# Transformer layer with MLA and MoBA attention and 32 routed experts

A Trainium2 kernel in Tile, and a series of changes to it. Each change is traced through the code, then its result is given.

The kernel runs one layer over 512 tokens: normalised projections, two attention branches, a gated mix, the output projection and a mixture of 32 experts taken as 16 pairs. For a pair, 128 rows (two experts of 64 slots) are gathered, transposed, put through `gate_up`, `act_T` and `down_products`, and then returned to the residual `x2`. Most pairs return through one-hot matmuls in `combine`; the pairs in `VIA` store their rows in the DRAM tile `yd`, from which `take_slots` gathers them by token. PSUM is split after attention into `gp` (two banks), `yp` (two) and `mp` (four), and expert weights rotate through SBUF slots chosen by `new_w`. PE and Pool keep program order in `experts`, dependences between accesses of a tile become semaphore waits, except between two PE instructions, which get queue order only, and `after` adds explicit edges.

## The inputs

The reference program's inputs, by name, type and shape:

~~~text
x: float32 [1, 512, 1024]
attn_norm: float32 [1, 1024]
w_in: float32 [1, 1024, 4640]
q_norm: float32 [1, 768]
w_uq: float32 [1, 768, 768]
kv_norm: float32 [1, 256]
w_ukv: float32 [1, 256, 1024]
w_o_mla: float32 [1, 512, 1024]
w_o_moba: float32 [1, 512, 1024]
w_out: float32 [1, 1024, 1024]
ffn_norm: float32 [1, 1024]
w_router_group: float32 [1, 1024, 4]
b_router_group: float32 [1, 4]
w_router_expert: float32 [1, 4, 1024, 8]
b_router_expert: float32 [1, 4, 8]
w_exp_gate: float32 [1, 32, 1024, 256]
w_exp_up: float32 [1, 32, 1024, 256]
w_exp_down: float32 [1, 32, 256, 1024]
final_norm: float32 [1024]
~~~

## The kernel

This version passes the check below. Parts that the changes do not touch are left out, as marked.

~~~python
import math
from contextlib import ExitStack
import numpy as np
import concourse.bass as bass
import concourse.tile as tile
from concourse import mybir
from concourse.masks import make_identity
F32 = mybir.dt.float32
F32R = mybir.dt.float32r
BF16 = mybir.dt.bfloat16
F16 = mybir.dt.float16
I32 = mybir.dt.int32
U32 = mybir.dt.uint32
AF = mybir.ActivationFunctionType
ALU = mybir.AluOpType
AX = mybir.AxisListType
PSUM = bass.MemoryType.PSUM
P = 128
T = 512
NT = T // P
D = 1024
KD = D // P
QL, KVL, KR = 768, 256, 32
CC = QL + KVL + KR
H = 8
EPS = 1e-6
NEG = -1e30
NE = 32
NH = 20
VIA = (1, 3, 5, 7, 9)
class Layer:
    def __init__(self, ctx, tc, io):
        self.ctx, self.tc, self.nc, self.io = ctx, tc, tc.nc, io
    def evac_split(self, hi, lo, ps):
        nc = self.nc
        nc.scalar.copy(hi, ps)
        return nc.vector.tensor_tensor(lo, ps, hi.bitcast(F32), ALU.subtract)
    def load_raw(self, src, shape):
        raw = self.wp.tile([P, *shape], F32, name="wraw", tag="wraw")
        self.last_raw = self.nc.sync.dma_start(raw, src)
        return raw
    def split(self, raw, gain=None):
        nc = self.nc
        hi = self.wp.tile(list(raw.shape), F32R, name="whi", tag="whi")
        lo = self.wp.tile(list(raw.shape), F32R, name="wlo", tag="wlo")
# ... lines 46 to 56 left out
    def load_split(self, src, shape, gain=None):
        return self.split(self.load_raw(src, shape), gain)
    def half(self, name, dt=F32, shape=(2048,)):
        return self.big.tile([P] + list(shape), dt, name=name, tag="big")
    def ktiles(self, name, dt=F32, n=2):
        hs = [self.half(name, dt, (4, T)) for _ in range(n)]
        return hs
    def proj(self, w, groups, act_hi, act_lo, ncols, evac, gain):
        nc = self.nc
        ps = [self.acc.tile([P, 512], F32, name="pacc", tag="acc") for _ in range(NT)]
# ... lines 67 to 83 left out
    def rope(self, dst, src, cc, ss, nh, half, f, tmp=None):
        nc = self.nc
        r = 2 * half
        t1, t2 = tmp or (self.rw.tile([P, nh, r], F32, name=n, tag=n, bufs=1) for n in ("rope1", "rope2"))
        def mul(o, a, b):
            b = b.unsqueeze(1).to_broadcast([P, nh, b.shape[1]])
            if f is None:
                nc.vector.tensor_tensor(o, a, b, ALU.mult)
            else:
                nc.vector.scalar_tensor_tensor(o, a, f, b, ALU.mult, ALU.mult)
# ... lines 94 to 99 left out
    def setup(self):
        nc, tc, ctx, io = self.nc, self.tc, self.ctx, self.io
        self.const = ctx.enter_context(tc.tile_pool(name="const", bufs=1, side="left"))
        self.small = ctx.enter_context(tc.tile_pool(name="small", bufs=1, side="left"))
        self.big = ctx.enter_context(tc.tile_pool(name="big", bufs=16, side="left"))
        c = self.const
        self.ident = c.tile([P, P], F32, name="ident")
        make_identity(nc, self.ident)
        self.mhalf = c.tile([P, 1], F32, name="mhalf")
        nc.gpsimd.memset(self.mhalf, -0.5)
        self.eps = c.tile([P, 1], F32, name="eps")
        c.tile([P, 16], F32, name="pad")
        nc.gpsimd.memset(self.eps, EPS * D)
    def load_consts(self):
        nc, io, c = self.nc, self.io, self.rw
        self.mask = c.tile([P, T], BF16, name="mask", bufs=1)
        self.after(nc.gpsimd.dma_start(self.mask, io["mask"]), self.started)
        self.rt = c.tile([P, NT, 96], F32, name="ropet", bufs=1)
        self.load_late(self.rt, io["rope"].rearrange("(t p) c -> p t c", p=P))
        self.ccA = [self.rt[:, t, 0:32] for t in range(NT)]
        self.ssA = [self.rt[:, t, 32:64] for t in range(NT)]
        self.ccB = [self.rt[:, t, 64:80] for t in range(NT)]
        self.ssB = [self.rt[:, t, 80:96] for t in range(NT)]
    def normed_T(self):
# ... lines 124 to 131 left out
        warm = self.mp.tile([P, 512], F32, name="ptr", tag="m")
        for i in range(12):
            nc.tensor.transpose(warm[:, 0:P], self.ident, self.ident)
        E = mybir.EngineType
# ... lines 136 to 160 left out
    def norm_factor(self, r, x, junk, n):
        nc = self.nc
        nc.scalar.activation(junk, x, AF.Square, accum_out=r)
        self.norm_power(r, n)
    def norm_power(self, r, n):
        nc = self.nc
        nc.gpsimd.tensor_scalar(r, r, 1.0 / n, EPS, ALU.mult, ALU.add)
        nc.gpsimd.tensor_tensor(r, r, self.mhalf, ALU.pow)
    def transpose_split(self, src, nblk, dst, k0, t):
        nc = self.nc
        g = 0
        while g < nblk:
            n = min(4 - (k0 + g) % 4, nblk - g)
            ps = self.mp.tile([P, 512], F32, name="ptr", tag="m")
# ... lines 175 to 181 left out
    def w_in_view(self, c0, nc_):
        w = self.io["w_in"][0]
        def v(k0, nk):
            return w[k0 * P:(k0 + nk) * P, c0:c0 + nc_].rearrange("(j p) f -> p j f", p=P)
        return v
    def mla_compress(self):
# ... lines 188 to 193 left out
        W = CC // 3
        def norm(t, a, c0, c1):
            c = craw[t // 2][:, t % 2, c0:c1]
            r = self.r[:, a, t:t + 1]
            self.norm_factor(r, c, junk[:, t % 2, c0:c1], c1 - c0)
            nc.vector.tensor_scalar(c, c, r, None, ALU.mult)
            self.transpose_split(c, (c1 - c0) // P, self.cT, c0 // P, t)
# ... lines 201 to 219 left out
        ps = self.mp.tile([P, 512], F32, name="ptr", tag="m")
# ... lines 221 to 224 left out
    def mla_qkv(self):
# ... lines 226 to 231 left out
        ps = self.mp.tile([P, 512], F32, name="ptr", tag="m")
# ... lines 233 to 240 left out
        raw = self.wp.tile([P, 2, 512], F32, name="wraw", tag="wraw")
# ... lines 242 to 244 left out
        for t in range(NT):
            ts = slice(t * P, (t + 1) * P)
            ps = self.acc.tile([P, 512], F32, name="pacc", tag="acc")
# ... lines 248 to 256 left out
        raw = self.wp.tile([P, 6, 256], F32, name="wraw", tag="wraw")
# ... lines 258 to 262 left out
        for t in range(NT):
            ts = slice(t * P, (t + 1) * P)
            ps = self.acc.tile([P, 512], F32, name="pacc", tag="acc")[:, 0:256]
# ... lines 266 to 272 left out
            pt = self.mp.tile([P, 512], F32, name="ptr", tag="m")
# ... lines 274 to 284 left out
    def load_nope(self, w, ms, nk, gain):
        n = len(ms)
        raw = self.wp.tile([P, nk, n * P], F32, name="wraw", tag="wraw")
        for k in range(nk):
            rk = raw[:, k].rearrange("p (m j c) -> p m j c", j=2, c=64)
            wk = w[:, k, 2 * ms[0]:2 * ms[0] + 2 * n].rearrange("p (m j) c -> p m j c", j=2)
            for j in range(2):
                self.nc.sync.dma_start(rk[:, :, j], wk[:, :, 1 - j, 0:64])
        return self.split(raw, gain)
    def nope(self, dst, ms, hi, lo, c_hi, c_lo):
        nc = self.nc
        for i, m in enumerate(ms):
            s = slice(i * P, (i + 1) * P)
            ps = self.acc.tile([P, 512], F32, name="pacc", tag="acc")
            n = len(c_hi)
            for k in range(n):
                nc.tensor.matmul(ps, hi[:, k, s], c_hi[k], start=k == 0, stop=False)
                nc.tensor.matmul(ps, hi[:, k, s], c_lo[k], start=False, stop=False)
                nc.tensor.matmul(ps, lo[:, k, s], c_hi[k], start=False, stop=k == n - 1)
            nc.scalar.copy(dst[1][0:64, m], ps[0:64])
            nc.vector.tensor_copy(dst[0][64:P, m], ps[64:P])
    def moba_qkv(self):
# ... lines 307 to 311 left out
        def split_T(which, t, qr):
            qf = qr.rearrange("p h c -> p (h c)")
            pt = self.mp.tile([P, 512], F32, name="ptr", tag="m")
            for m in range(4):
                nc.tensor.transpose(pt[:, m * P:(m + 1) * P], qf[:, m * P:(m + 1) * P], self.ident)
            ts = slice(t * P, (t + 1) * P)
            for h in range(2):
                own, other = (slice(64 * i, 64 * i + 64) for i in (h, 1 - h))
                src = pt[own].rearrange("p (a b) -> p a b", b=P)
                hi = (self.KB[0] if which else self.QB)[h][own, :, ts]
                lo = self.KB[1][h][own, :, ts] if which else self.QB[h][other, :, ts]
                nc.scalar.copy(hi, src)
                nc.vector.tensor_tensor(lo, src, hi.bitcast(F32), ALU.subtract)
                if which and t == NT - 1:
                    for kb in self.KB:
                        nc.scalar.dma_start(kb[h][other].bitcast(F32), kb[h][own].bitcast(F32))
        for which in range(2):
            def evac(t, ps, which=which):
                pv = ps.rearrange("p (h c) -> p h c", c=64)
                qr = self.rw.tile([P, 8, 64], F32, name="qrb", tag="rw")
                r = self.r[:, 0, t:t + 1]
                nc.scalar.mul(qr[:, :, 16:64], pv[:, :, 16:64], r)
                self.rope(qr[:, :, 0:16], pv[:, :, 0:16], self.ccB[t], self.ssB[t], 8, 8, r)
                if late:
                    split_T(*late.pop())
                late.append((which, t, qr))
            self.proj(self.w_in_view(CC + which * 512, 512), (4, 4), *self.hT, 512, evac, self.gx)
        split_T(*late.pop())
        def evac_v(t, ps):
            nc.scalar.mul(self.V[1][:, t, :], ps, self.r[:, 0, t:t + 1])
        self.proj(self.w_in_view(CC + 1024, 512), (4, 4), *self.hT, 512, evac_v, self.gx)
    def attention(self, br, pairs):
# ... lines 344 to 346 left out
        both = [self.acc.tile([P, 512], F32, name="pacc", tag="acc") for _ in range(2)] if br == 1 else None
        for m in pairs:
            O = self.op.tile([P, T], F32, name="O", tag="o")
            PT, Es = [], []
            for i in range(NT):
                n = (i + 1) * P
                qs = slice(i * P, n)
                S = both or [self.mp.tile([P, 512], F32, name="S", tag="m") for _ in range(2)]
                for h in range(2):
# ... lines 356 to 358 left out
                    N = max(n, 256)
# ... lines 360 to 362 left out
                for h in range(2):
                    E = self.rw.tile([P, n], F32, name="E", tag=f"E{i}", bufs=4)
                    mx = self.small.tile([P, 1], F32, name="mx", tag="mx", bufs=8)
                    sm = self.small.tile([P, 1], F32, name="sm", tag="sm", bufs=8)
# ... lines 367 to 372 left out
                    pt = self.mp.tile([P, 512], F32, name="ptr", tag="m")
                    for k in range(i + 1):
                        nc.tensor.transpose(pt[:, k * P:(k + 1) * P], E[:, k * P:(k + 1) * P], self.ident)
                    PT.append((nc.vector.tensor_copy if h else nc.scalar.copy)(E, pt[:, :n]))
                    Es.append((i, h, E))
            first = None
            for i, k in ((i, k) for i in range(NT) for k in range(i + 1)):
                for h in range(2):
                    hh = 2 * m + h
                    E = Es[2 * i + h][2]
                    mm = nc.tensor.matmul(O[64 * h:64 * h + 64, i * P:(i + 1) * P], self.V[br][:, k, hh * 64:(hh + 1) * 64],
                                          E[:, k * P:(k + 1) * P], start=k == 0, stop=k == i)
                    if first is None:
                        first = mm
                        for c in PT[2:]:
                            self.after(mm, c)
            self.evac_split(self.oT[br][0][:, m], self.oT[br][1][:, m], O)
    def gate_T(self, c0):
        nc = self.nc
        G = self.ktiles("gate")
        for ch in range(4):
            hi, lo = self.load_split(self.w_in_view(c0 + ch * 256, 256)(0, KD), (KD, 256), self.gx)
            for dd in range(2):
                d = ch * 2 + dd
                ds = slice(dd * P, (dd + 1) * P)
                ps = self.acc.tile([P, 512], F32, name="pacc", tag="acc")
                for k in range(KD):
# ... lines 400 to 404 left out
    def mix(self, Ga, Gb):
        nc, io = self.nc, self.io
        HT = T // 2
        self.mT = [[self.half(n, F32R, (KD, HT)) for _ in range(2)] for n in ("mThi", "mTlo")]
        for ch in range(4):
# ... lines 410 to 412 left out
            for dd in range(2):
# ... lines 414 to 416 left out
                for G, W, br in ((Ga, Wa, 0), (Gb, Wb, 1)):
# ... lines 418 to 420 left out
                    ps = self.acc.tile([P, 512], F32, name="pacc", tag="acc")
# ... lines 422 to 431 left out
    def attn_out(self):
# ... lines 433 to 437 left out
        w = io["w_out"][0].rearrange("(j p) f -> p j f", p=P)
        def mm(ps, t, k, hi, lo):
            ah, al = (self.mT[i][t // 2][:, k, (t % 2) * P:(t % 2 + 1) * P] for i in range(2))
            nc.tensor.matmul(ps, ah, hi, start=k == 0, stop=False)
            nc.tensor.matmul(ps, ah, lo, start=False, stop=False)
            nc.tensor.matmul(ps, al, hi, start=False, stop=k == KD - 1)
        def add(t, ps, cs):
            nc.vector.tensor_tensor(self.x2[t][:, cs], self.x2[t][:, cs], ps, ALU.add)
        ps = [self.acc.tile([P, 512], F32, name="pacc", tag="acc") for _ in range(NT)]
# ... lines 447 to 453 left out
        self.x2T = self.bl.tile([P, D], F32, name="x2T", tag="t4", bufs=1).rearrange("p (h c) -> p h c", h=2)
        ws = [self.load_split(w[:, :, c:c + 256], (KD, 256)) for c in (512, 768)]
        self.junk = self.bl.tile([P, D], F32, name="junk", tag="xg", bufs=1)
        self.hot = self.bl.tile([P, T], F32, name="hot", tag="S", bufs=1).rearrange("p (t s) -> p t s", s=P)
        units = [(p, t) for p in range(2) for t in range(NT)]
        lg = self.op.tile([P, T], F32, name="O", tag="o")
        self.lg = lg[:, 0:160].rearrange("p (t c) -> p t c", c=40)
        self.ix = lg[:, 160:176]
        E = mybir.EngineType
        with self.tc.manual_schedule(engines={E.PE, E.DVE, E.Activation, E.Pool}):
            R, last = {}, []
            for u in range(len(units) + 2):
# ... lines 466 to 468 left out
                if here:
                    p, t = units[u]
                    hi, lo = ws[p]
                    ps = self.acc.tile([P, 512], F32, name="pacc", tag="acc")[:, 0:256]
# ... lines 473 to 475 left out
                if end == 0:
                    self.rows_T = [self.acc.tile([P, 512], F32, name="pacc", tag="acc") for _ in range(2)]
                    self.take_rows(0, range(4))
                if u == 2:
                    nc.scalar.activation(self.small.tile([P, 1], F32, name="exp"), self.x2[0][:, 0:1], AF.Exp, scale=0.0)
# ... lines 481 to 531 left out
    def first_rows(self):
        nc = self.nc
        self.xT0 = self.new_xT()
        for g in range(2):
            self.scale_T(self.rows_T[g], self.xT0, g, 2, self.gcol)
        nc.scalar.activation(self.small.tile([P, 1], F32, name="silu"), self.mhalf, AF.Silu)
        self.xf = self.const.tile([P, NE // 2], F32, name="xf")
        self.xi = self.const.tile([P, NE // 2], I32, name="xi")
    def tokens(self):
        nc = self.nc
        self.last_slots()
        nc.vector.tensor_copy(self.xf, self.ix)
        nc.vector.tensor_scalar(self.xi, self.xf, 1024.0, None, ALU.add)
    def take_rows(self, t, blocks):
        for j in blocks:
            self.nc.tensor.matmul(self.rows_T[j // 4][:, j % 4 * P:(j % 4 + 1) * P],
                                  self.x2[t][:, j * P:(j + 1) * P], self.hot[:, t],
                                  start=j % 4 == 0 and t == 0, stop=t == NT - 1, skip_group_check=True)
    def take_weights(self):
        nc = self.nc
        ps = self.mp.tile([P, 512], F32, name="ptr", tag="m")[:, 0:NE + 1]
        for t in range(NT):
            nc.tensor.matmul(ps, self.hot[:, t], self.W[:, t], start=t == 0, stop=t == NT - 1)
        sw = self.slot_weights(0, ps, nc.vector.tensor_copy)
        nc.vector.tensor_copy(sw[:, 1:2], ps[:, NE:NE + 1])
        return sw[:, 0:1], sw[:, 1:2]
    def clean_rows(self):
        rows = self.new_rows()
        for r in rows:
            self.nc.gpsimd.memset(r, 0.0)
        return rows
    def new_rows(self):
        return (self.bl.tile([P, D], F32, name="xg", tag="xg", bufs=1),
                self.bl.tile([P, NE + 1], F32, name="wg", tag="wg", bufs=2))
    def load_late(self, dst, src):
        self.after(self.nc.sync.dma_start(dst, src), self.first_raw)
    def route_setup(self):
        nc, tc, io, c = self.nc, self.tc, self.io, self.const
        self.dram = dp = self.ctx.enter_context(tc.tile_pool(name="dram", bufs=1, space=bass.MemoryType.DRAM))
        self.x2d = dp.tile([T, D], F32, name="x2d")
        self.yd = dp.tile([len(VIA) * P, D], F32, name="yd")
        self.Wd = dp.tile([T, NE + 1], F32, name="Wd")
        self.wr = c.tile([P, KD, 40], F32, name="wr")
# ... lines 575 to 579 left out
        self.gpj = c.tile([P, KD], F32, name="gpj")
        self.load_late(self.gpj, io["ffn_norm"][0].rearrange("(p j) -> p j", p=P))
        self.gcol = gcol = c.tile([P, KD], F32, name="gcol")
        self.load_late(gcol, io["ffn_norm"][0].rearrange("(j p) -> p j", p=P))
        nc.vector.tensor_scalar(self.gpj, self.gpj, 32.0, None, ALU.mult)
        nc.vector.tensor_scalar(gcol, gcol, 32.0, None, ALU.mult)
        nc.vector.tensor_tensor(self.wr, self.wr, gcol.unsqueeze(2).to_broadcast([P, KD, 40]), ALU.mult)
        self.rb = c.tile([P, 40], F32, name="rb")
        nc.gpsimd.memset(self.rb, -3e38)
# ... lines 589 to 591 left out
        self.rc = c.tile([P, 33 + NT + NE], F32, name="rc")
        self.load_late(self.rc, io["rconst"])
        self.iota32 = self.rc[:, 0:32]
        self.slot = self.rc[:, 32:33]
        self.token = self.rc[:, 33:33 + NT]
        self.base = self.rc[:, 33 + NT:]
        self.tri = c.tile([P, 2, P], F16, name="tri")
        self.after(nc.gpsimd.dma_start(self.tri, io["tri"]), self.started)
        self.tm = c.tile([P, T], F16, name="tm")
        self.after(nc.gpsimd.dma_start(self.tm, io["tm"]), self.started)
        self.M = c.tile([P, NT, NE], F16, name="M")
        self.Mk = c.tile([P, NT, 2, NE], F32, name="Mk")
        self.place = c.tile([P, NT, 2], F32, name="place")
        self.sq = c.tile([P, 2, NT], F32, name="sq")
        self.W = c.tile([P, NT, NE + 1], F32, name="W")
        self.iotaU = c.tile([P, NE], U32, name="iotaU")
        nc.vector.tensor_copy(self.iotaU, self.iota32)
    def new_w(self):
        i = self.nw % NH
        self.nw += 1
        if i == 0:
            return self.bl.tile([P, 2048], F32, name="w", tag="w", bufs=1)
        pool, tag = {11: (self.wp, "wraw"), 12: (self.wp, "wraw"), 13: (self.wp, "whi"), 14: (self.wp, "wlo"),
                     19: (self.wp, "wlo")}.get(i, (self.big, "big"))
        return pool.tile([P, 2048], F32, name="w", tag=tag)
    def load(self, dst, src):
        d = self.nc.sync.dma_start(dst, src)
        if len(self.loads) >= 3:
            self.after(d, self.loads[-3])
        self.loads.append(d)
    def load_w(self, src, how):
        w = self.new_w()
        self.load(w, src.rearrange(how, p=P))
        return w
    def load_rows(self, src):
        w = self.new_w()
        self.load(w.rearrange("p (j f) -> p j f", j=KD), src.rearrange("(j p) f -> p j f", p=P))
        return w
    def after(self, inst, earlier):
        self.tc.add_manual_dep(_ins(inst), _ins(earlier).name,
                               mybir.DependencyInfo(mybir.DependencyClass.Sync, mybir.DependencyReason.DATA),
                               reason="loads in flight")
    def load_gu(self, q):
        io = self.io
        if q == 0:
            ws = [[self.load_rows(io[n][0, e]) for e in range(2)] for n in ("w_exp_gate", "w_exp_up")]
            return list(zip(*ws))
        ws = [[self.load_w(io[n][0, 2 * q + e], "(p j) f -> p (j f)") for e in range(2)]
              for n in ("w_exp_gate", "w_exp_up")]
        return list(zip(*ws))
    def load_d(self, q):
        if q == NE // 2 - 1:
            ws = [self.new_w() for _ in range(2)]
            for h in range(2):
                hs = slice(h * 512, h * 512 + 512)
                for e in range(2):
                    src = self.io["w_exp_down"][0, 2 * q + e].rearrange("(p j) d -> p j d", p=P)
                    self.load(ws[e].rearrange("p (j d) -> p j d", j=2)[:, :, hs], src[:, :, hs])
            return ws
        return [self.load_w(self.io["w_exp_down"][0, 2 * q + e], "(p j) d -> p (j d)") for e in range(2)]
    def row_index(self):
        return self.small.tile([P, 1], I32, name="xi", tag="xi", bufs=4)
    def gather_rows(self, xi, rows=None):
        nc = self.nc
        xg, wg = rows or self.new_rows()
        for dst, src in ((xg, self.x2d), (wg, self.Wd)):
            nc.gpsimd.indirect_dma_start(out=dst, out_offset=None, in_=src,
                                         in_offset=bass.IndirectOffsetOnAxis(ap=xi, axis=0),
                                         bounds_check=T - 1, oob_is_err=False)
        return xg, wg
    def slot_weights(self, q, wg, copy):
        sw = self.small.tile([P, 2], F32, name="sw", tag="sw", bufs=3)
        for e in range(2):
            es = slice(64 * e, 64 * e + 64)
            c = copy(sw[es, 0:1], wg[es, 2 * q + e:2 * q + e + 1])
            if q:
                self.after(c, self.acted)
        return sw
    def gathered_T(self, xg, xT, g):
        nc = self.nc
        ps = self.mp.tile([P, 512], F32, name="ptr", tag="m")
        for j in range(4):
            nc.tensor.transpose(ps[:, j * P:(j + 1) * P], xg.rearrange("s (p j) -> s j p", j=KD)[:, g * 4 + j], self.ident)
        self.scale_T(ps, xT, g, 2 * (1 - g))
    def scale_T(self, ps, xT, g, n, gain=None):
        nc = self.nc
        gains = (self.gpj if gain is None else gain)[:, g * 4:g * 4 + 4]
        for j in range(n):
            nc.scalar.mul(xT[:, g * 4 + j], ps[:, j * P:(j + 1) * P], gains[:, j:j + 1])
        nc.vector.tensor_tensor(xT[:, g * 4 + n:g * 4 + 4], ps[:, n * P:].rearrange("p (a b) -> p a b", b=P),
                                gains[:, n:4].unsqueeze(2).to_broadcast([P, 4 - n, P]), ALU.mult)
    def new_xT(self):
        return self.bl.tile([P, D], F32, name="xT", tag="t4", bufs=1).rearrange("p (a b) -> p a b", b=P)
    def gate_up(self, gu, xT, r, between):
        nc = self.nc
        GU = [self.gp.tile([P, T], F32, name=n, tag=n) for n in ("G", "U")]
        a = self.bl.tile([P, 256], F32, name="a", tag="a", bufs=1)
        ap = a.rearrange("s (j p) -> s p j", p=P)
        for i in range(2):
            for j in range(KD):
                for e in range(2):
                    es = slice(64 * e, 64 * e + 64)
                    nc.tensor.matmul(GU[i][es, 0:256], xT[:, j, es], gu[e][i][:, j * 256:(j + 1) * 256],
                                     start=j == 0, stop=j == KD - 1)
                between(i * KD + j)
            gu_p = GU[i][:, 0:256].rearrange("s (p j) -> s p j", j=2)
            if i == 0:
                nc.scalar.activation(ap, gu_p, AF.Silu, scale=r())
        nc.vector.scalar_tensor_tensor(ap, gu_p, r(), ap, ALU.mult, ALU.mult)
        return a, GU[0][:, 256:512]
    def act_T(self, a, ps):
        nc = self.nc
        for j in range(2):
            nc.tensor.transpose(ps[:, j * P:(j + 1) * P], a[:, j * P:(j + 1) * P], self.ident)
        aT = a.rearrange("p (a b) -> p a b", b=P)
        self.acted = nc.scalar.copy(aT, ps.rearrange("p (a b) -> p a b", b=P))
        return aT
    def down(self, wd, aT, sw, half):
        return self.down_split(self.down_products(wd, aT, half), sw, half)
    def down_products(self, wd, aT, half):
        nc = self.nc
        yp = self.yp.tile([P, 512], F32, name="yp", tag="y")
        for j in range(2):
            for e in range(2):
                es = slice(64 * e, 64 * e + 64)
                nc.tensor.matmul(yp[es], aT[:, j, es], wd[e][:, j * D + half * 512:j * D + half * 512 + 512],
                                 start=j == 0, stop=j == 1)
        return yp
    def down_split(self, yp, sw, half):
        nc = self.nc
        yh, yl = (self.yhl[:, (2 * half + i) * 512:(2 * half + i + 1) * 512] for i in range(2))
        nc.scalar.mul(yh, yp, sw)
        nc.vector.scalar_tensor_tensor(yl, yp, sw, yh.bitcast(F32), ALU.mult, ALU.subtract)
        return yh, yl
    def one_hot(self, xf):
        S = self.bl.tile([P, T], F32R, name="S", tag="S", bufs=1)
        self.nc.vector.tensor_scalar(S, self.tm, xf, None, ALU.is_equal)
        return S
    def combine(self, S, y, half, t):
        nc = self.nc
        hs = slice(half * 512, half * 512 + 512)
        cp = self.mp.tile([P, 512], F32, name="cp", tag="m")
        nc.tensor.matmul(cp, S[:, t * P:(t + 1) * P], y[0], start=True, stop=False)
        nc.tensor.matmul(cp, S[:, t * P:(t + 1) * P], y[1], start=False, stop=True)
        nc.vector.tensor_tensor(self.x2[t][:, hs], self.x2[t][:, hs], cp, ALU.add)
    def slot_rows(self):
        nc, c = self.nc, self.const
        rows = c.tile([P, NT, 2], F32, name="yrows")
        far = c.tile([P, NT, 2], F32, name="far")
        junk = c.tile([P, NE], F32, name="yjunk")
        for t in range(NT):
            for i in range(2):
                nc.vector.scalar_tensor_tensor(junk, self.Mk[:, t, i], 1.0, self.base, ALU.mult, ALU.mult,
                                               accum_out=rows[:, t, i:i + 1])
        nc.vector.tensor_scalar(far, self.place, 1088.5, float(1 << 20), ALU.is_gt, ALU.mult)
        nc.vector.tensor_tensor(rows, rows, self.place, ALU.add)
        self.yi = c.tile([P, NT, 2], I32, name="yi")
        nc.vector.tensor_tensor(self.yi, rows, far, ALU.add)
    def down_out(self, wd, aT, sw, q):
        nc = self.nc
        y = self.bl.tile([P, D], F32, name="y", tag="yd", bufs=2)
        for h in range(2):
            nc.scalar.mul(y[:, h * 512:h * 512 + 512], self.down_products(wd, aT, h), sw)
        i = VIA.index(q) * P
        nc.gpsimd.dma_start(self.yd[i:i + P], y)
    def take_slots(self, t, i):
        nc = self.nc
        y = self.bl.tile([P, D], F32, name="y", tag="yd", bufs=2)
        nc.gpsimd.memset(y, 0.0)
        nc.gpsimd.indirect_dma_start(out=y, out_offset=None, in_=self.yd,
                                     in_offset=bass.IndirectOffsetOnAxis(ap=self.yi[:, t, i:i + 1], axis=0),
                                     bounds_check=len(VIA) * P - 1, oob_is_err=False)
        return t, y
    def experts(self):
        nc, tc = self.nc, self.tc
        NP = NE // 2
        wgu, wd = {}, {}
        for q in range(3):
            wgu[q], wd[q] = self.load_gu(q), self.load_d(q)
        self.yhl = self.wp.tile([P, 2048], F32R, name="yhl", tag="whi")
        with tc.manual_schedule(engines={mybir.EngineType.PE, mybir.EngineType.Pool}):
            xT, sw, xg = {0: self.xT0}, {}, {}
            S, y, todo, taken = None, None, [], []
            for q in range(NP):
                if q > 0 and q + 2 < NP:
                    wgu[q + 2], wd[q + 2] = self.load_gu(q + 2), self.load_d(q + 2)
                    if q + 2 == NP - 1:
                        self.load_final()
                r = wg[:, NE:NE + 1] if q else None
                def some(n):
                    for _ in range(min(n, len(todo))):
                        self.combine(S, y[todo[0][0]], *todo[0])
                        todo.pop(0)
                def between(j):
                    if q == 0 and j == 3:
                        self.tokens()
                        xg[1] = self.gather_rows(self.xi[:, 1:2], self.rows)
                    if q == 0 and j == 5:
                        sw[0] = self.take_weights()
                    if q == 0 and j == 9:
                        self.count_blocks()
                a = self.gate_up(wgu.pop(q), xT.pop(q), lambda: r if q else sw[0][1], between)
                def next_rows():
                    xT[q + 1] = self.new_xT()
                    for g in range(2):
                        self.gathered_T(xg[q + 1][0], xT[q + 1], g)
                if q == 0:
                    next_rows()
                n = min(len(todo), 4) if VIA[0] <= q <= VIA[-1] + 1 else len(todo)
                some((n + 1) // 2 + (n > 4))
                aT = self.act_T(*a)
                if q:
                    sw[q] = [self.slot_weights(q, wg, nc.scalar.copy)[:, 0:1]]
                some(n // 2 - (n > 4))
                if 0 < q < NP - 1:
                    next_rows()
                if q + 1 < NP:
                    wg = xg.pop(q + 1)[1]
                if q + 2 < NP:
                    xg[q + 2] = self.gather_rows(self.xi[:, q + 2:q + 3])
                if q == 1:
                    self.slot_rows()
                for t, r in taken:
                    nc.vector.tensor_tensor(self.x2[t], self.x2[t], r, ALU.add)
                t = q - VIA[-1] - 1
                taken = [self.take_slots(t, i) for i in range(2)] if 0 <= t < NT else []
                dn = wd.pop(q)
                if q in VIA:
                    self.down_out(dn, aT, sw[q][0], q)
                    continue
                S = self.one_hot(self.xf[:, q:q + 1])
                y = [None, None]
                todo = [(h, t) for h in range(2) for t in range(NT)]
                if q == NP - 1:
                    self.last(S, dn, aT, sw[q][0])
                    break
                for h in range(2):
                    y[h] = self.down(dn, aT, sw[q][0], h)
    def last(self, S, dn, aT, sw):
        nc, E = self.nc, mybir.EngineType
        self.out = [self.big.tile([P, 2, D], F32, name="fin", tag="big") for _ in range(2)]
        with self.tc.manual_schedule(engines={E.DVE, E.Activation}):
            nc.scalar.mul(self.fin[:, 0], self.fin[:, 0], D ** 0.5)
            yp = [self.down_products(dn, aT, h) for h in range(2)]
            y = [self.down_split(yp[0], sw, 0), None]
            self.combine(S, y[0], 0, 0)
            y[1] = self.down_split(yp[1], sw, 1)
            for t in range(NT):
                if t + 1 < NT:
                    self.combine(S, y[0], 0, t + 1)
                self.combine(S, y[1], 1, t)
                if t == 0:
                    o = self.out[0][:, 0]
                    nc.gpsimd.tensor_tensor(o, self.x2[0], self.fin[:, 0], ALU.mult)
                self.final_factor(t)
                if t:
                    self.final_power(t)
                if t == NT - 2:
                    self.final_power(0)
            nc.scalar.mul(o, o, self.rf[0])
            nc.sync.dma_start(self.io["out"][0, 0:P, :], o)
            for t in range(1, NT):
                self.final_scale(t, 2 if t == NT - 1 else 1)
    def load_final(self):
        nc = self.nc
        self.fin = self.big.tile([P, 2, D], F32, name="fin", tag="big")
        nc.sync.dma_start(self.fin[:, 0], self.io["final_norm"].unsqueeze(0).to_broadcast([P, D]))
    def final_factor(self, t):
        nc = self.nc
        self.rf[t] = r = self.small.tile([P, 1], F32, name="rstd", tag="rstd", bufs=4)
        nc.scalar.activation(self.fin[:, 1], self.x2[t], AF.Square, accum_out=r)
        nc.scalar.activation(r, r, AF.Identity, bias=self.eps)
    def final_power(self, t):
        self.nc.gpsimd.tensor_tensor(self.rf[t], self.rf[t], self.mhalf, ALU.pow)
    def final_scale(self, t, parts=1):
        n = D // parts
        for c in range(0, D, n):
            cs = slice(c, c + n)
            o = self.out[t // 2][:, t % 2, cs]
            self.nc.vector.scalar_tensor_tensor(o, self.x2[t][:, cs], self.rf[t], self.fin[:, 0, cs], ALU.mult, ALU.mult)
            self.nc.sync.dma_start(self.io["out"][0, t * P:(t + 1) * P, cs], o)
    def count_blocks(self):
        nc, c = self.nc, self.const
        ps = self.mp.tile([P, 512], F32, name="ptr", tag="m")
        for u in range(NT):
            nc.tensor.matmul(ps[0:1, 0:NE], self.tri[:, 1, 0:1], self.M[:, u], start=u == 0, stop=u == NT - 1)
        most, nb, ge = (c.tile([1, n], F32, name=m) for m, n in (("most", 1), ("nb", 1), ("ge", NE)))
        nc.vector.tensor_reduce(most, ps[0:1, 0:NE], AX.X, ALU.max)
        nc.vector.scalar_tensor_tensor(ge, self.iota32[0:1], 64.0, most.to_broadcast([1, NE]), ALU.mult, ALU.is_lt,
                                       accum_out=nb)
        self.nblk = c.tile([1, 1], I32, name="nblk")
        nc.vector.tensor_copy(self.nblk, nb)
    def overflow(self):
        nc, tc, io, c = self.nc, self.tc, self.io, self.const
        n = nc.values_load(self.nblk, min_val=0, max_val=T // 64, skip_runtime_bounds_check_because="at most 512 tokens")
        with tc.If(n > 1):
# ... lines 888 to 891 left out
            zd = self.dram.tile([NE, T], F16, name="Zd")
            zs = self.half("zs", F16, (T,))[0:NE]
            zp = self.mp.tile([P, 512], F32, name="ptr", tag="m")[0:NE]
# ... lines 895 to 911 left out
    def overflow_pair(self, e0, ov, zb, slot, ecol, zd):
# ... lines 913 to 921 left out
        xf = self.small.tile([P, 1], F32, name="xf", tag="xf", bufs=6)
        hit = self.mp.tile([P, 512], F32, name="ptr", tag="m")
# ... lines 924 to 927 left out
        sw = self.small.tile([P, 1], F32, name="sw", tag="sw", bufs=3)
# ... lines 929 to 931 left out
        for g in range(2):
            self.gathered_T(xg, xT, g)
        aT = self.act_T(*self.gate_up([(ov[3 * e], ov[3 * e + 1]) for e in range(2)], xT, lambda: wg[:, NE:NE + 1], lambda j: None))
        S = self.one_hot(xf)
        for h in range(2):
            y = self.down([ov[2], ov[5]], aT, sw, h)
            for t in range(NT):
                self.combine(S, y, h, t)
    def run(self):
        tc, ctx = self.tc, self.ctx
        self.oT = [None, None]
        self.nw, self.loads, self.rf = 0, [], {}
        PS = dict(space=PSUM, reuse_waits="tile")
        SB = dict(reuse_waits="tile")
        ctx.enter_context(tc.tile_pool(name="edge", bufs=1, side="right")).tile([P, 24], F32, name="pad")
        self.wp = ctx.enter_context(tc.tile_pool(name="wp", bufs=2, side="right", **SB))
        with ExitStack() as a:
            self.acc = a.enter_context(tc.tile_pool(name="acc", bufs=4, **PS))
            self.mp = a.enter_context(tc.tile_pool(name="mp", bufs=3, **PS))
            self.op = a.enter_context(tc.tile_pool(name="op", bufs=1, **PS))
            with tc.tile_pool(name="rw", bufs=2, side="left", **SB) as self.rw:
                self.normed_T()
                self.load_consts()
                self.mla_compress()
                self.route_setup()
                self.mla_qkv()
                self.attention(0, range(4))
                self.moba_qkv()
                self.attention(1, range(4))
            self.bl = ctx.enter_context(tc.tile_pool(name="bl", bufs=3, side="left", **SB))
            Ga = self.gate_T(CC + 1536)
            Gb = self.gate_T(CC + 2560)
            self.mix(Ga, Gb)
            self.attn_out()
        self.gp = ctx.enter_context(tc.tile_pool(name="gp", bufs=1, **PS))
        self.yp = ctx.enter_context(tc.tile_pool(name="yp", bufs=2, **PS))
        self.mp = ctx.enter_context(tc.tile_pool(name="mp2", bufs=4, **PS))
        self.experts()
        self.overflow()
def _ins(x):
    return getattr(x, "ins", x)
class Route:
    def __init__(self, L, p, t):
        self.L, self.nc, self.p, self.t = L, L.nc, p, t
        self.x2 = L.x2[t]
        self.cols = ((0, 768), (768, D))[p]
        self.ts = slice(t * P, (t + 1) * P)
    def tmp(self, name, shape, dt=F32):
        return self.L.small.tile([P] + shape, dt, name=name, tag=name, bufs=4 if name == "AB" else 3)
# ... lines 981 to 993 left out
    def transposes(self):
# ... lines 995 to 997 left out
        for a in range(c0, c1, 512):
            n = min(512, c1 - a)
            ps = L.mp.tile([P, 512], F32, name="ptr", tag="m")
# ... lines 1001 to 1005 left out
    def products(self):
        L = self.L
        self.lg = L.lg[:, self.t]
        for j, xT in self.xT:
            self.nc.tensor.matmul(self.lg, xT, L.wr[:, j], start=j == 0 and self.t == 0, stop=j == KD - 1,
                                  skip_group_check=True)
# ... lines 1012 to 1024 left out
    def choose_experts(self):
        nc, L = self.nc, self.L
        self.v8, vi = self.tmp("v8", [8]), self.tmp("vi", [8], U32)
        nc.vector.max(self.v8, self.es)
        nc.vector.max_index(vi, self.v8, self.es)
        self.Mk = L.Mk[:, self.t]
        nc.vector.tensor_tensor(self.Mk, L.iotaU.unsqueeze(1).to_broadcast([P, 2, NE]),
                                vi[:, 0:2].unsqueeze(2).to_broadcast([P, 2, NE]), ALU.is_equal)
        nc.vector.tensor_tensor(L.M[:, self.t], self.Mk[:, 0], self.Mk[:, 1], ALU.add)
    def ranks(self):
        nc, L, t = self.nc, self.L, self.t
        N = L.mp.tile([P, 512], F32, name="ptr", tag="m")[:, 0:NE]
        for u in range(t + 1):
            nc.tensor.matmul(N, L.tri[:, int(u < t)], L.M[:, u], start=u == 0, stop=u == t)
        self.at(L.hot[:, t].rearrange("p (e s) -> p e s", e=2), N[:, 0:2])
        self.N = N
    def at(self, out, n):
        slots = self.L.tm[:, 0:64].unsqueeze(1).to_broadcast([P, 2, 64])
        self.nc.vector.scalar_tensor_tensor(out, slots, 2049.0, n.unsqueeze(2).to_broadcast([P, 2, 64]),
                                            ALU.add, ALU.is_equal)
    def places(self):
        nc, L, t, N = self.nc, self.L, self.t, self.N
        n = L.place[:, t]
        for c in range(2):
            nc.vector.scalar_tensor_tensor(self.es, self.Mk[:, c], 1.0, N, ALU.mult, ALU.mult, accum_out=n[:, c:c + 1])
        self.at(self.AB[:, :, 0:64], n)
    def slots(self):
        nc, L, t = self.nc, self.L, self.t
        for e in range(2):
            for c in range(2):
                nc.tensor.matmul(L.ix[64 * e:64 * e + 64], self.AB[:, c, 0:64],
                                 self.AB[:, c, 64:96].rearrange("p (q e) -> p e q", e=2)[:, e],
                                 start=False, stop=t == NT - 1 and c == 1, skip_group_check=True)
# ... lines 1058 to 1067 left out
    def weights(self):
# ... lines 1069 to 1074 left out
        W = self.W[:, 0:NE]
        nc.vector.tensor_scalar(W, self.Mk[:, 0], w[:, 0:1], None, ALU.mult)
        nc.vector.scalar_tensor_tensor(W, self.Mk[:, 1], w[:, 1:2], W, ALU.mult, ALU.add)
def shape_consts():
    out = {}
    def tab(half):
        e = (-np.arange(half, dtype=np.float32) / np.float32(half)).astype(np.float32)
        inv = np.power(np.float32(500000.0), e).astype(np.float32)
        ang = np.arange(T, dtype=np.float32)[:, None] * inv[None, :]
        c, s = np.cos(ang).astype(np.float32), np.sin(ang).astype(np.float32)
        return [c, c, -s, s]
    out["rope"] = np.ascontiguousarray(np.concatenate(tab(16) + tab(8), axis=1))
    q = np.arange(P)[:, None]
    c = np.arange(T)[None, :]
    out["mask"] = np.where(c <= q + 384, np.float32(0), np.float32(NEG)).astype(np.float32)
    tri = np.ones((P, 2, P), np.float32)
    tri[:, 0] = np.arange(P)[:, None] <= np.arange(P)[None, :]
    tri[:, 0] += 1024.0 * np.eye(P)
    out["tri"] = tri
    rc = np.zeros((P, 33 + NT + NE), np.float32)
    rc[:, 0:32] = np.arange(32)
    rc[:, 32] = 1025 + np.arange(P) % 64
    rc[:, 33 + NT:] = [64 * (2 * VIA.index(i // 2) + i % 2) - 1025 if i // 2 in VIA else 1 << 20 for i in range(NE)]
    rc[:, 33:33 + NT] = np.arange(P)[:, None] + P * np.arange(NT)[None, :] - 1024
    out["rconst"] = rc
    out["tm"] = np.broadcast_to(np.arange(T, dtype=np.float32) - 1024, (P, T)).copy()
    return out
INS = ("x", "attn_norm", "w_in", "q_norm", "w_uq", "kv_norm", "w_ukv", "w_o_mla", "w_o_moba", "w_out",
       "ffn_norm", "w_router_group", "b_router_group", "w_router_expert", "b_router_expert",
       "w_exp_gate", "w_exp_up", "w_exp_down", "final_norm")
def body(tc, io):
    with ExitStack() as ctx:
        L = Layer(ctx, tc, io)
        L.setup()
        L.run()
def kernel(**inputs):
# ... lines 1111 to 1116 left out
    for n, a in data.items():
        arrays[f"in_{n}_dram"] = a = np.ascontiguousarray(a)
        io[n] = nc.dram_tensor(f"in_{n}_dram", a.shape, mybir.dt.from_np(a.dtype), kind="ExternalInput").ap()
    io["out"] = nc.dram_tensor("out_0_dram", (1, T, D), F32, kind="ExternalOutput").ap()
# ... lines 1121 to 1125 left out
~~~

## The check

Each version is built for the chip and then run in the instruction-level simulator with its race detector on. The run must end, and the outputs must be finite and agree with the reference within bounds. A version can fail by a data race (a PSUM bank conflict among them), a semaphore race, a deadlock, NaN or inf, wrong values, a read of memory that it has not written, or a refusal by the build. The simulator fills memory that was never written with NaN and refuses most reads of bytes that still belong to an earlier tile. Tile gives a tile its slot at its first write; tiles of one tag take their slots in the order in which the code first writes them, while other ready work may be reordered; a deadlock over slots is found when the kernel is built.

## Change 1, to the kernel above

~~~diff
--- before.py
+++ after.py
@@ -27,7 +27,7 @@
 NEG = -1e30
 NE = 32
 NH = 20
-VIA = (1, 3, 5, 7, 9)
+VIA = (1, 2, 4, 5, 7, 8, 9)
 class Layer:
     def __init__(self, ctx, tc, io):
         self.ctx, self.tc, self.nc, self.io = ctx, tc, tc.nc, io
@@ -309,6 +309,9 @@
         self.KB = [self.ktiles(n, F32R) for n in ("KBhi", "KBlo")]
         self.V[1] = self.half("Vb", F32, (NT, 512))
         late = []
+        for i in range(0, len(VIA) * P, T):
+            n = min(T, len(VIA) * P - i)
+            nc.sync.dma_start(self.yd[i:i + n], self.io["x"][0, 0:n, :])
         def split_T(which, t, qr):
             qf = qr.rearrange("p h c -> p (h c)")
             pt = self.mp.tile([P, 512], F32, name="ptr", tag="m")
@@ -589,12 +592,13 @@
         self.load_late(self.rb[:, 0:4], io["b_router_group"][0:1, :].to_broadcast([P, 4]))
         self.load_late(self.rb[:, 8:40], io["b_router_expert"].rearrange("o g e -> o (g e)")
                           .to_broadcast([P, 32]))
-        self.rc = c.tile([P, 33 + NT + NE], F32, name="rc")
+        self.rc = c.tile([P, 33 + NT + NE + len(VIA)], F32, name="rc")
         self.load_late(self.rc, io["rconst"])
         self.iota32 = self.rc[:, 0:32]
         self.slot = self.rc[:, 32:33]
         self.token = self.rc[:, 33:33 + NT]
-        self.base = self.rc[:, 33 + NT:]
+        self.base = self.rc[:, 33 + NT:33 + NT + NE]
+        self.own = self.rc[:, 33 + NT + NE:]
         self.tri = c.tile([P, 2, P], F16, name="tri")
         self.after(nc.gpsimd.dma_start(self.tri, io["tri"]), self.started)
         self.tm = c.tile([P, T], F16, name="tm")
@@ -607,8 +611,11 @@
         self.iotaU = c.tile([P, NE], U32, name="iotaU")
         nc.vector.tensor_copy(self.iotaU, self.iota32)
     def new_w(self):
-        i = self.nw % NH
+        i = (self.nw - 1) % NH
         self.nw += 1
+        if self.nw == 1:
+            self.yy = self.bl.tile([P, 2048], F32, name="w", tag="yd", bufs=1)
+            return self.yy
         if i == 0:
             return self.bl.tile([P, 2048], F32, name="w", tag="w", bufs=1)
         pool, tag = {11: (self.wp, "wraw"), 12: (self.wp, "wraw"), 13: (self.wp, "whi"), 14: (self.wp, "wlo"),
@@ -747,16 +754,25 @@
         nc.vector.tensor_tensor(rows, rows, self.place, ALU.add)
         self.yi = c.tile([P, NT, 2], I32, name="yi")
         nc.vector.tensor_tensor(self.yi, rows, far, ALU.add)
+        free = c.tile([P, NE // 2], F32, name="free")
+        nc.vector.tensor_scalar(free, self.xf, -0.5, float(1 << 20), ALU.is_gt, ALU.mult)
+        self.yw = c.tile([P, len(VIA)], I32, name="yw")
+        for i, q in enumerate(VIA):
+            nc.vector.tensor_tensor(self.yw[:, i:i + 1], free[:, q:q + 1], self.own[:, i:i + 1], ALU.add)
+    def new_y(self):
+        self.ny += 1
+        return self.yy[:, self.ny % 2 * D:self.ny % 2 * D + D]
     def down_out(self, wd, aT, sw, q):
         nc = self.nc
-        y = self.bl.tile([P, D], F32, name="y", tag="yd", bufs=2)
+        y = self.new_y()
         for h in range(2):
             nc.scalar.mul(y[:, h * 512:h * 512 + 512], self.down_products(wd, aT, h), sw)
-        i = VIA.index(q) * P
-        nc.gpsimd.dma_start(self.yd[i:i + P], y)
+        i = VIA.index(q)
+        nc.gpsimd.indirect_dma_start(out=self.yd, out_offset=bass.IndirectOffsetOnAxis(ap=self.yw[:, i:i + 1], axis=0),
+                                     in_=y, in_offset=None, bounds_check=len(VIA) * P - 1, oob_is_err=False)
     def take_slots(self, t, i):
         nc = self.nc
-        y = self.bl.tile([P, D], F32, name="y", tag="yd", bufs=2)
+        y = self.new_y()
         nc.gpsimd.memset(y, 0.0)
         nc.gpsimd.indirect_dma_start(out=y, out_offset=None, in_=self.yd,
                                      in_offset=bass.IndirectOffsetOnAxis(ap=self.yi[:, t, i:i + 1], axis=0),
@@ -786,7 +802,7 @@
                     if q == 0 and j == 3:
                         self.tokens()
                         xg[1] = self.gather_rows(self.xi[:, 1:2], self.rows)
-                    if q == 0 and j == 5:
+                    if q == 0 and j == KD - 1:
                         sw[0] = self.take_weights()
                     if q == 0 and j == 9:
                         self.count_blocks()
@@ -797,12 +813,13 @@
                         self.gathered_T(xg[q + 1][0], xT[q + 1], g)
                 if q == 0:
                     next_rows()
-                n = min(len(todo), 4) if VIA[0] <= q <= VIA[-1] + 1 else len(todo)
-                some((n + 1) // 2 + (n > 4))
+                n = -(-len(todo) // next(d for d in range(1, NP) if q + d - 1 not in VIA))
+                first = n if n < 4 else (n + 1) // 2 + (n > 4)
+                some(first)
                 aT = self.act_T(*a)
                 if q:
                     sw[q] = [self.slot_weights(q, wg, nc.scalar.copy)[:, 0:1]]
-                some(n // 2 - (n > 4))
+                some(n - first)
                 if 0 < q < NP - 1:
                     next_rows()
                 if q + 1 < NP:
@@ -940,7 +957,7 @@
     def run(self):
         tc, ctx = self.tc, self.ctx
         self.oT = [None, None]
-        self.nw, self.loads, self.rf = 0, [], {}
+        self.nw, self.ny, self.loads, self.rf = 0, 0, [], {}
         PS = dict(space=PSUM, reuse_waits="tile")
         SB = dict(reuse_waits="tile")
         ctx.enter_context(tc.tile_pool(name="edge", bufs=1, side="right")).tile([P, 24], F32, name="pad")
@@ -1091,11 +1108,12 @@
     tri[:, 0] = np.arange(P)[:, None] <= np.arange(P)[None, :]
     tri[:, 0] += 1024.0 * np.eye(P)
     out["tri"] = tri
-    rc = np.zeros((P, 33 + NT + NE), np.float32)
+    rc = np.zeros((P, 33 + NT + NE + len(VIA)), np.float32)
     rc[:, 0:32] = np.arange(32)
     rc[:, 32] = 1025 + np.arange(P) % 64
-    rc[:, 33 + NT:] = [64 * (2 * VIA.index(i // 2) + i % 2) - 1025 if i // 2 in VIA else 1 << 20 for i in range(NE)]
+    rc[:, 33 + NT:33 + NT + NE] = [64 * (2 * VIA.index(i // 2) + i % 2) - 1025 if i // 2 in VIA else 1 << 20 for i in range(NE)]
     rc[:, 33:33 + NT] = np.arange(P)[:, None] + P * np.arange(NT)[None, :] - 1024
+    rc[:, 33 + NT + NE:] = np.arange(P)[:, None] + P * np.arange(len(VIA))[None, :]
     out["rconst"] = rc
     out["tm"] = np.broadcast_to(np.arange(T, dtype=np.float32) - 1024, (P, T)).copy()
     return out
~~~

The change sends seven expert pairs through `yd` instead of five, prefills `yd` from `x`, scatters only filled slots by `yw`, stages rows in halves of `yy`, and repaces the combines. Two things are to be checked: whether every `yd` row that `yi` names is written through `yw` before `take_slots` gathers it, and whether each half of `yy` is free of earlier readers when `new_y` hands it out.

`slot_rows` runs at `q == 1`, ahead of that pair's `down_out`. A token in slot s of expert 2q+e has `place` 1025+s, so with i the pair's index in `VIA`, `yi` is 64(2i+e)-1025+1025+s = 128i+64e+s. `self.own` is p+128i with p = 64e+s: the same row. `xf` there is token-1024, at most -513, so `free` is 0 and `yw` stays within 895. An empty slot sums to 0, gets 1<<20 and is dropped, and no `yi` names it. Prefill (512+384 rows), scatters and gathers all access `yd`, so the scatters wait for the prefill and the gathers for the scatters; pair 9 scatters before `take_slots` starts at `q` = 10.

`yy` is one tile, first holding expert 0's gate weights. Seven `down_out` calls take halves 1,0,1,0,1,0,1; eight `take_slots` calls then alternate 0,1. The `taken` additions precede the next two memsets in the code, so every write waits for the matmuls, scatter or addition that read its half.

The divisor is 1 outside `VIA`, so `todo` empties before `one_hot` replaces `S`. `take_weights` at j = 7 still precedes `r()`.

Verdict: it passes the check.

Result: the version passed the check.

## Change 2, to the kernel above

~~~diff
--- before.py
+++ after.py
@@ -708,9 +708,10 @@
         return aT
     def down(self, wd, aT, sw, half):
         return self.down_split(self.down_products(wd, aT, half), sw, half)
-    def down_products(self, wd, aT, half):
-        nc = self.nc
-        yp = self.yp.tile([P, 512], F32, name="yp", tag="y")
+    def down_products(self, wd, aT, half, at=None):
+        nc = self.nc
+        pool, tag = at or (self.yp, "y")
+        yp = pool.tile([P, 512], F32, name="yp", tag=tag)
         for j in range(2):
             for e in range(2):
                 es = slice(64 * e, 64 * e + 64)
@@ -727,13 +728,24 @@
         S = self.bl.tile([P, T], F32R, name="S", tag="S", bufs=1)
         self.nc.vector.tensor_scalar(S, self.tm, xf, None, ALU.is_equal)
         return S
-    def combine(self, S, y, half, t):
+    def combine(self, S, y, half, t, at=None):
         nc = self.nc
         hs = slice(half * 512, half * 512 + 512)
-        cp = self.mp.tile([P, 512], F32, name="cp", tag="m")
+        sums = self.sums.get((half, t))
+        if sums is not None:
+            for yi in y:
+                nc.tensor.matmul(sums, S[:, t * P:(t + 1) * P], yi, start=False, stop=yi is y[1], skip_group_check=True)
+            return
+        pool, tag = at or (self.mp, "m")
+        cp = pool.tile([P, 512], F32, name="cp", tag=tag)
         nc.tensor.matmul(cp, S[:, t * P:(t + 1) * P], y[0], start=True, stop=False)
         nc.tensor.matmul(cp, S[:, t * P:(t + 1) * P], y[1], start=False, stop=True)
         nc.vector.tensor_tensor(self.x2[t][:, hs], self.x2[t][:, hs], cp, ALU.add)
+    def seed(self):
+        for t, pool, tag in ((NT - 2, self.mp, "m"), (NT - 1, self.yp, "y")):
+            for h in range(2):
+                self.sums[h, t] = ps = pool.tile([P, 512], F32, name="sum", tag=tag)
+                self.nc.scalar.copy(ps, self.x2[t][:, h * 512:h * 512 + 512])
     def slot_rows(self):
         nc, c = self.nc, self.const
         rows = c.tile([P, NT, 2], F32, name="yrows")
@@ -782,6 +794,9 @@
                     for _ in range(min(n, len(todo))):
                         self.combine(S, y[todo[0][0]], *todo[0])
                         todo.pop(0)
+                if q == NP - 1:
+                    self.seed()
+                    todo = [(h, t) for t in (0, 2, 1, 3) for h in range(2)]
                 def between(j):
                     if q == 0 and j == 3:
                         self.tokens()
@@ -940,7 +955,7 @@
     def run(self):
         tc, ctx = self.tc, self.ctx
         self.oT = [None, None]
-        self.nw, self.loads, self.rf = 0, [], {}
+        self.nw, self.loads, self.rf, self.sums = 0, [], {}, {}
         PS = dict(space=PSUM, reuse_waits="tile")
         SB = dict(reuse_waits="tile")
         ctx.enter_context(tc.tile_pool(name="edge", bufs=1, side="right")).tile([P, 24], F32, name="pad")
~~~

The change has `seed` copy `x2` for the last two token blocks into PSUM tiles `sums`, onto which `combine` accumulates with `start=False` during the last pair. Two things are to be checked: whether `down_products` in `last` can get its slots of tag `y` beside the tiles in `sums`, and whether the totals in `sums` reach `x2` before `final_factor` and `final_scale` read it.

Pool `yp` has `bufs=2`. At `q == NP - 1`, `seed` takes tag `y` for t = 3, h = 0 and 1. Each `nc.scalar.copy` is a first write, so once `down_split` has read pair 14's two tiles, both slots belong to `sums`. `last` still calls `self.down_products(dn, aT, h)` without `at`, so its two tiles need tag `y` as well, with no slot left.

The seeded tiles are not finished: `combine` for half 0 and half 1 of t = 3 in `last` still accumulates into them. Those matmuls read `y[0]` and `y[1]`, which `down_split` makes from `yp[0]` and `yp[1]`. The first matmul into `yp[0]` therefore waits for a slot, the slot for `combine`, `combine` for `down_split`, and `down_split` for that same matmul. The circle is closed.

The second place holds another fault. `combine` returns early for t = 2 and 3 and no line copies `sums` to `x2`, so `final_factor` and `final_scale` would read totals without pairs 14 and 15. The slot circle is met first, because it stops the build before any value is computed.

Verdict: it deadlocks.

Result: the version deadlocked.

~~~text
DeadlockException: Deadlock detected!
Tile yp_6229 (needed by I-6230, InstMatmult from kernel.py::718) is waiting for a slot of tag 'y' of pool 'yp' (bufs=2); all of that tag's slots are held by sum_6151, sum_6153.
If the tiles on a line above must be live at the same time, raise bufs= for their tag or give some of them another tag.
  line 1136, in kernel: with tile.TileContext(nc) as tc:
~~~

## Change 3, to the kernel above

~~~diff
--- before.py
+++ after.py
@@ -108,7 +108,6 @@
         self.mhalf = c.tile([P, 1], F32, name="mhalf")
         nc.gpsimd.memset(self.mhalf, -0.5)
         self.eps = c.tile([P, 1], F32, name="eps")
-        c.tile([P, 16], F32, name="pad")
         nc.gpsimd.memset(self.eps, EPS * D)
     def load_consts(self):
         nc, io, c = self.nc, self.io, self.rw
@@ -552,9 +551,7 @@
         ps = self.mp.tile([P, 512], F32, name="ptr", tag="m")[:, 0:NE + 1]
         for t in range(NT):
             nc.tensor.matmul(ps, self.hot[:, t], self.W[:, t], start=t == 0, stop=t == NT - 1)
-        sw = self.slot_weights(0, ps, nc.vector.tensor_copy)
-        nc.vector.tensor_copy(sw[:, 1:2], ps[:, NE:NE + 1])
-        return sw[:, 0:1], sw[:, 1:2]
+        return self.slot_weights(0, ps, nc.vector)
     def clean_rows(self):
         rows = self.new_rows()
         for r in rows:
@@ -616,8 +613,8 @@
         return pool.tile([P, 2048], F32, name="w", tag=tag)
     def load(self, dst, src):
         d = self.nc.sync.dma_start(dst, src)
-        if len(self.loads) >= 3:
-            self.after(d, self.loads[-3])
+        if len(self.loads) >= 2:
+            self.after(d, self.loads[-2])
         self.loads.append(d)
     def load_w(self, src, how):
         w = self.new_w()
@@ -659,14 +656,13 @@
                                          in_offset=bass.IndirectOffsetOnAxis(ap=xi, axis=0),
                                          bounds_check=T - 1, oob_is_err=False)
         return xg, wg
-    def slot_weights(self, q, wg, copy):
+    def slot_weights(self, q, wg, eng):
         sw = self.small.tile([P, 2], F32, name="sw", tag="sw", bufs=3)
         for e in range(2):
             es = slice(64 * e, 64 * e + 64)
-            c = copy(sw[es, 0:1], wg[es, 2 * q + e:2 * q + e + 1])
-            if q:
-                self.after(c, self.acted)
-        return sw
+            eng.tensor_copy(sw[es, 0:1], wg[es, 2 * q + e:2 * q + e + 1])
+        eng.tensor_copy(sw[:, 1:2], wg[:, NE:NE + 1])
+        return sw[:, 0:1], sw[:, 1:2]
     def gathered_T(self, xg, xT, g):
         nc = self.nc
         ps = self.mp.tile([P, 512], F32, name="ptr", tag="m")
@@ -704,7 +700,7 @@
         for j in range(2):
             nc.tensor.transpose(ps[:, j * P:(j + 1) * P], a[:, j * P:(j + 1) * P], self.ident)
         aT = a.rearrange("p (a b) -> p a b", b=P)
-        self.acted = nc.scalar.copy(aT, ps.rearrange("p (a b) -> p a b", b=P))
+        nc.scalar.copy(aT, ps.rearrange("p (a b) -> p a b", b=P))
         return aT
     def down(self, wd, aT, sw, half):
         return self.down_split(self.down_products(wd, aT, half), sw, half)
@@ -753,7 +749,7 @@
         for h in range(2):
             nc.scalar.mul(y[:, h * 512:h * 512 + 512], self.down_products(wd, aT, h), sw)
         i = VIA.index(q) * P
-        nc.gpsimd.dma_start(self.yd[i:i + P], y)
+        nc.scalar.dma_start(self.yd[i:i + P], y)
     def take_slots(self, t, i):
         nc = self.nc
         y = self.bl.tile([P, D], F32, name="y", tag="yd", bufs=2)
@@ -761,7 +757,7 @@
         nc.gpsimd.indirect_dma_start(out=y, out_offset=None, in_=self.yd,
                                      in_offset=bass.IndirectOffsetOnAxis(ap=self.yi[:, t, i:i + 1], axis=0),
                                      bounds_check=len(VIA) * P - 1, oob_is_err=False)
-        return t, y
+        nc.vector.tensor_tensor(self.x2[t], self.x2[t], y, ALU.add)
     def experts(self):
         nc, tc = self.nc, self.tc
         NP = NE // 2
@@ -771,13 +767,14 @@
         self.yhl = self.wp.tile([P, 2048], F32R, name="yhl", tag="whi")
         with tc.manual_schedule(engines={mybir.EngineType.PE, mybir.EngineType.Pool}):
             xT, sw, xg = {0: self.xT0}, {}, {}
-            S, y, todo, taken = None, None, [], []
+            S, y, todo = None, None, []
             for q in range(NP):
                 if q > 0 and q + 2 < NP:
                     wgu[q + 2], wd[q + 2] = self.load_gu(q + 2), self.load_d(q + 2)
                     if q + 2 == NP - 1:
                         self.load_final()
-                r = wg[:, NE:NE + 1] if q else None
+                if q:
+                    sw[q] = self.slot_weights(q, wg, nc.gpsimd)
                 def some(n):
                     for _ in range(min(n, len(todo))):
                         self.combine(S, y[todo[0][0]], *todo[0])
@@ -790,7 +787,7 @@
                         sw[0] = self.take_weights()
                     if q == 0 and j == 9:
                         self.count_blocks()
-                a = self.gate_up(wgu.pop(q), xT.pop(q), lambda: r if q else sw[0][1], between)
+                a = self.gate_up(wgu.pop(q), xT.pop(q), lambda: sw[q][1], between)
                 def next_rows():
                     xT[q + 1] = self.new_xT()
                     for g in range(2):
@@ -800,8 +797,6 @@
                 n = min(len(todo), 4) if VIA[0] <= q <= VIA[-1] + 1 else len(todo)
                 some((n + 1) // 2 + (n > 4))
                 aT = self.act_T(*a)
-                if q:
-                    sw[q] = [self.slot_weights(q, wg, nc.scalar.copy)[:, 0:1]]
                 some(n // 2 - (n > 4))
                 if 0 < q < NP - 1:
                     next_rows()
@@ -811,10 +806,9 @@
                     xg[q + 2] = self.gather_rows(self.xi[:, q + 2:q + 3])
                 if q == 1:
                     self.slot_rows()
-                for t, r in taken:
-                    nc.vector.tensor_tensor(self.x2[t], self.x2[t], r, ALU.add)
-                t = q - VIA[-1] - 1
-                taken = [self.take_slots(t, i) for i in range(2)] if 0 <= t < NT else []
+                if 0 <= q - VIA[-1] - 2 < NT:
+                    for i in range(2):
+                        self.take_slots(q - VIA[-1] - 2, i)
                 dn = wd.pop(q)
                 if q in VIA:
                     self.down_out(dn, aT, sw[q][0], q)
@@ -943,7 +937,6 @@
         self.nw, self.loads, self.rf = 0, [], {}
         PS = dict(space=PSUM, reuse_waits="tile")
         SB = dict(reuse_waits="tile")
-        ctx.enter_context(tc.tile_pool(name="edge", bufs=1, side="right")).tile([P, 24], F32, name="pad")
         self.wp = ctx.enter_context(tc.tile_pool(name="wp", bufs=2, side="right", **SB))
         with ExitStack() as a:
             self.acc = a.enter_context(tc.tile_pool(name="acc", bufs=4, **PS))
~~~

The change drops two pads, allows two weight loads in flight, copies slot weights on GpSimd at the start of each pair after the first, stores `yd` from the scalar queue, and adds gathered rows inside `take_slots`. Two things are to be checked: whether `sw[q]` holds the gathered `wg` values from `gate_up` through its last use, and whether every `down_out` store has landed in `yd` before `take_slots` gathers from it.

From `q` = 1 on, `slot_weights` fills one `sw` tile: column 0 by copies on partitions 0:64 and 64:128, column 1 by a third. They wait for the gather of `wg`, which stands earlier in Pool's program (pair 1's in `between(3)`, the others two pairs before), so nothing behind them is needed. Pair 0's source is PSUM, and `take_weights` passes `nc.vector`, at j = 5, before `sw[q][1]` is read. `gate_up` and the down steps then read `sw[q]`. Tag `sw` has three slots, so pair q+3 replaces the tile after those reads; `wg` has two, and pair q+2 refills one after the copies.

Five stores of 128 rows fill all 640 rows of `yd`. The last is issued at `q` = 9, the first gather at `q` = 11. The queues differ, but both access the tile `yd`, so a gather waits for the stores' full counts, which the Trainium skill, "DMA: Bandwidth & Descriptors", gives as the sign that data has landed. Each addition reads its `y` before that slot is refilled; t = 3 is added at `q` = 14.

`self.loads[-2]` is always an earlier load, and the pads were never written.

Verdict: it passes the check.

Result: the version passed the check.

## Change 4, on top of change 1

~~~diff
--- before.py
+++ after.py
@@ -311,7 +311,7 @@
         late = []
         for i in range(0, len(VIA) * P, T):
             n = min(T, len(VIA) * P - i)
-            nc.sync.dma_start(self.yd[i:i + n], self.io["x"][0, 0:n, :])
+            self.after(nc.sync.dma_start(self.yd[i:i + n], self.io["x"][0, 0:n, :]), self.first_pv)
         def split_T(which, t, qr):
             qf = qr.rearrange("p h c -> p (h c)")
             pt = self.mp.tile([P, 512], F32, name="ptr", tag="m")
@@ -387,6 +387,8 @@
                                           E[:, k * P:(k + 1) * P], start=k == 0, stop=k == i)
                     if first is None:
                         first = mm
+                        if (br, m) == (0, 0):
+                            self.first_pv = mm
                         for c in PT[2:]:
                             self.after(mm, c)
             self.evac_split(self.oT[br][0][:, m], self.oT[br][1][:, m], O)
~~~

The change makes the DMAs that prefill `yd` from `x` wait for `first_pv`, the first probability-value matmul of `attention(0, ...)`. Two things are to be checked: whether `first_pv` is set before `moba_qkv` uses it and needs no load queued behind the waiting prefill, and whether the prefill still lands in `yd` before the first scatter in `down_out`.

`run` calls `attention(0, range(4))` before `moba_qkv`, and its first `m` is 0, so the first matmul into `O` stores `self.first_pv` before `self.after` reads it. The edge runs from that matmul to each of the two prefill DMAs. The matmul needs `self.V[0]`, the `E` tiles, the copies in `PT[2:]` and the projections behind them, all written in the code before `moba_qkv`. A prefill becomes ready only after the matmul, and the matmul only after its loads, so those loads stand ahead on `nc.sync`. What queues behind the wait, such as the weights of `moba_qkv`, feeds nothing that `first_pv` reads. The wait ends.

The DMAs write rows 0 to 511 and 512 to 895, the whole of `yd`. The first scatter is in `down_out` at `q` = 1, on the same tile, and as a second write it waits for the prefill to complete. The new edge starts at an attention matmul, and no edge leads from a scatter back to the prefill. Each row that `yi` names is thus overwritten by its scatter after the prefill and before `take_slots` gathers it.

Verdict: it passes the check.

Result: the version passed the check.
